# A change to a kernel

A Trainium2 kernel in raw Bass. Each change is traced through the code before it is run; then its result is given, and at the end why.

## The inputs

From the reference program:

~~~python
D_MODEL = 1024
BATCH = 1
SEQ = 256
DEPTH = 1
GRID_W = 64
CTX_LEN = 256
EPS = 1e-6
N_MOD = 6
SGU_WIDTH = 1024
SGU_CHUNK = 128
SGU_GROUPS = 8
SGU_GROUP_DIM = SGU_WIDTH // SGU_GROUPS
GLA_HEADS = 4
GLA_KEY_DIM = D_MODEL // 2
GLA_VAL_DIM = D_MODEL
GLA_HEAD_K = GLA_KEY_DIM // GLA_HEADS
GLA_HEAD_V = GLA_VAL_DIM // GLA_HEADS
GLA_RANK = 16
GLA_GATE_NORMALIZER = 16.0
GLA_CHUNK = 64
D_FF = 2816
CONV_K = 3
IN_SPLITS = (SGU_WIDTH, SGU_WIDTH, GLA_KEY_DIM, GLA_VAL_DIM, D_MODEL, D_MODEL, GLA_KEY_DIM, GLA_VAL_DIM, 2 * GLA_RANK)
D_IN = sum(IN_SPLITS)
OFF_KVG = sum(IN_SPLITS[:6])
DEPTH_2 = 2
N_MIXERS = 2
N_META = 16
GDN_HEADS = 8
GDN_HEAD_DIM = 128
GDN_WIDTH = GDN_HEADS * GDN_HEAD_DIM
GDN_CONV = 4
CHUNK = 64
META_PAD = (-N_META) % CHUNK
SC_WIDTH = D_MODEL
SC_CONV = 3
FFN_CONV = 3
N_LAYERS_A = (DEPTH_2 + 1) // 2
N_LAYERS_B = DEPTH_2 // 2
ALPHA = (2.0 * DEPTH_2) ** 0.25
BETA_INIT = (8.0 * DEPTH_2) ** -0.25
LN_EPS = 1e-5
RMS_EPS = 1e-6
L2_EPS = 1e-6
def setup_inputs(seed=0):
    out = dict(first_inputs(seed))
    for name, value in second_inputs(seed + 1).items():
        if name != "x":
            out[name + "_2"] = value
    return out
def setup_inputs(seed=0):
    import zlib
    import numpy as np
    out = dict(_drawn_inputs(seed))
    spreads = {}
    factors = {'c_ctx': 3.712,
     'b_ada': 4.296,
     'sgu_ln_g': 7.745,
     'sgu_ln_b': 64.0,
     'sgu_b': 3.903,
     'gla_b2': 8.0,
     'gla_norm_g': 4.202,
     'ffn_conv_b': 8.0,
     'a_norm_2': 22.965}
    for name, (base, spread) in spreads.items():
        noise = np.random.default_rng([zlib.crc32(name.encode()), seed]).standard_normal(out[name].shape)
        drawn = base * np.exp(spread * noise) if base else spread * noise
        out[name] = __import__('jax').numpy.asarray(drawn.astype(out[name].dtype))
    for name, factor in factors.items():
        out[name] = (out[name] * factor).astype(out[name].dtype)
    return out
~~~

## The kernel

This version passes the check below. Parts that the changes do not touch are left out, as marked.

~~~python
from contextlib import ExitStack
import numpy as np
import concourse.bass as bass
from concourse import mybir
F32 = mybir.dt.float32
F32R = mybir.dt.float32r
I32 = mybir.dt.int32
ALU = mybir.AluOpType
ACT = mybir.ActivationFunctionType
ds = bass.ds
P = 128
D = 1024
KD = D // P
N1 = 256
META = 16
N2 = META + N1
FF = 2816
KF = FF // P
# ... lines 19 to 24 left out
SLOTS = 4
UB = 8
CHUNKS = [(0, 16), (16, 128), (144, 128)]
# ... lines 28 to 43 left out
UNIT0, TILE0 = {}, {}
_u = _t = 0
for _name, _tiles, _units in LINEARS:
    UNIT0[_name], TILE0[_name] = _u, _t
# ... lines 48 to 56 left out
def bass_two_blocks(nc, a, out):
    ctx = ExitStack()
    with ctx:
        base = nc.sbuf_base + (-nc.sbuf_base) % 64
        where = [base]
        def at(name, shape, offset, dt=F32):
            return nc.alloc_sbuf_tensor_at(name, shape, dt, offset=offset)
# ... lines 64 to 71 left out
        w_hi = sb("w_hi", [P, SLOTS, UB, P], F32R)
        w_lo = sb("w_lo", [P, SLOTS, UB, P], F32R)
# ... lines 74 to 83 left out
        mod = sb("mod", [P, 2, 48])
# ... lines 85 to 88 left out
        gain = sb("gain", [P, 3, KD])
        eps6 = sb("eps6", [P, 2])
        part_sum = sb("part_sum", [P, N2])
# ... lines 92 to 100 left out
        rstd = sb("rstd", [P, 2 * N1])
# ... lines 102 to 104 left out
        sq = sb("sq", [P, KD, N2])
        arena = where[0]
# ... lines 107 to 158 left out
        ucv = at("ucv", [P, KD, N2], arena)
        row_move, row_sq, row_std, row_mean = (at(f"row_{n}", [P, N2], off + 8704 + 1088 * i)
                                               for i, n in enumerate(("move", "sq", "std", "mean")))
        cols = at("cols", [P, 4, 4], off + 8704 + 4352)
# ... lines 163 to 168 stand in the diff
        kr = at("kr", [P, HN, N2], arena)
        sz = at("sz", [P, HN, N2], arena)
        qr = at("qr", [P, HN, N2], arena + 8704)
        ksq = at("ksq", [P, HN, N2], area_s)
# ... lines 173 to 180 left out
        for c in (1, 2):
            o_ = arena + 17408 + 12288 * (c - 1)
            B = {n: at(f"{n}{c}", [P, HN, P], o_ + 4096 * i) for i, n in enumerate(("mt", "tt", "uu"))}
# ... lines 184 to 217 left out
        banks = [ctx.enter_context(nc.psum_tensor(f"bank{i}", [P, 512], F32)) for i in range(8)]
        def sems(names):
            return [sem(n) for n in names.split()]
        landed = [sem(f"landed{i}") for i in range(SLOTS)]
        hi_ready, lo_ready, unit_used, banks_free = sems("hi_ready lo_ready unit_used banks_free")
# ... lines 223 to 232 left out
        part_seq, sum_seq, sum_ready, warm, sq_seq, var_ready, mean_sq = sems("part_seq sum_seq sum_ready warm sq_seq var_ready mean_sq")
# ... lines 234 to 236 left out
        cols_ready, conv_scaled, val_scaled, rows_back, h_scaled = sems(
            "cols_ready conv_scaled val_scaled rows_back h_scaled")
        cx_scaled, v_ready, u_gated, tile_summed = sems("cx_scaled v_ready u_gated tile_summed")
        sq_ready, ms_ready, std_ready, mean_ready, cent_ready, normed = sems(
            "sq_ready ms_ready std_ready mean_ready cent_ready normed")
        split_hi, split_ready = sems("split_hi split_ready")
# ... lines 243 to 262 left out
        og01_ready, og01_hi, og2_ready = sems("og01_ready og01_hi og2_ready")
        stage_done = sem("stage_done")
        taken = {b: sem(f"bank{b}_taken") for b in (0, 1, 4, 5, 6, 7)}
        out_ready, stored = sems("out_ready stored")
# ... lines 267 to 273 stand in the diff
        half0 = (a_hi[:, :, 0:N1], a_lo[:, :, 0:N1])
        half1 = (a_hi[:, :, N1:], a_lo[:, :, N1:])
        def pair_bank(k):
            return banks[4 + k % 4][:, (k // 4) * N1:(k // 4 + 1) * N1]
        COLS0 = {"up1": 0, "b_cx": 2 * KF, "b_b": 2 * KF + 16, "up2": 2 * KF + 24}
# ... lines 279 to 282 left out
        def out_of(name):
            return TILE0[name] + TILES_OF[name] + 4
        GROUP0, GROUPS = UNIT0["w_v"] + SLOTS, 4
        reset = banks[6][:, :]
# ... lines 287 to 292 stand in the diff
            return (pair + 1) * TAPS[i] + (TAPS0[i] + TAPS[i] // 2 - 1)
        def banks_of(pair):
            return 2 * (pair % 4), 2 * (pair % 4) + 1
        def pairs(engine, first, last, step):
# ... lines 297 to 339 left out
        def _(sp):
            def small(dst, src, s):
                sp.dma_start(dst, src).then_inc(s, 16)
            def unit(src, s):
                sp.dma_start(w_raw[:, s], src).then_inc(landed[s], 16)
# ... lines 345 to 348 left out
            for j in range(4):
                if j >= 2:
                    sp.wait_ge(ada_done, j - 1)
                for half in range(2):
                    ks_ = slice(4 * half, 4 * half + 4)
                    sp.dma_start(adab[j % 2][:, ks_], a["w_ada_first"][j][:, ks_]).then_inc(ada_in[j % 2][half], 16)
# ... lines 355 to 366 left out
            def ada_rows(p):
                ring = ADA_RING[p]
                if ring in ADA_RING[:p]:
                    last = max(i for i in range(p) if ADA_RING[i] == ring)
                    sp.wait_ge(row_used, last + 1)
                sp.dma_start(adaw[ring][:], a["w_ada"][p].rearrange("p t d -> p (t d)").rearrange("p (t d) -> p t d", t=2)) \
                    .then_inc(row_in[ring], 16)
            u0 = 0
            for name, parts in STREAMS:
                if parts is None:
                    with sp.Fori(0, 2) as it:
                        for j in range(4):
                            for b, (k0, kn) in enumerate(DOWN_SPLIT):
                                n = 3 * j + b
                                sp.wait_ge(lo_ready, it * 12 + (u0 + n - 3))
                                unit_src = a[name][ds(it * 4 + j, 1), :, k0:k0 + kn] \
                                    .rearrange("o p k m -> (o p) k m")
# ... lines 384 to 389 stand in the diff
                        small(wba[:, :, 0:HN], a["w_ba"][:, :, HN:], gdn_in)
                        small(wba[:, :, 32:], a["w_ba"][:, :, 0:HN], gdn_in)
                        small(sel[:], a["sel"], gdn_in)
                        small(pick[:], a["pick"], gdn_in)
# ... lines 394 to 397 left out
                n = sum(TILES_OF[x_] for x_ in parts)
                first = 0
                if u0 == 0:
                    def slot_units(first_unit, last_unit):
                        for u in range(first_unit, last_unit):
                            sp.wait_ge(lo_ready, u - 3)
                            stream_unit(name, u, u % SLOTS)
                    def group_blocks(g):
                        u = GROUP0 + SLOTS * g
                        for j in range(4):
                            ks_ = slice(2 * j, 2 * j + 2)
                            sp.wait_ge(block_lo, 8 * (g - 1) + 2 * j + 2)
                            sp.dma_start(w_raw[:, :, ks_], a[name][u:u + SLOTS, :, ks_].rearrange("o p k m -> p o k m")) \
                                .then_inc(landed[j], 16)
                    sp.wait_ge(std_ready, 2)
                    sp.wait_ge(ada_done, 3)
# ... lines 414 to 423 left out
                    sp.wait_ge(ada_done, 4)
                    ada_rows(6)
                    sp.wait_ge(w2_clear, 1)
# ... lines 427 to 443 left out
                    sp.wait_ge(kd_ready, 2)
# ... lines 445 to 491 left out
        def _(pe):
# ... lines 493 to 501 left out
            def begin(cols, ops, split, tiles, beside=None):
                for k in range(KD):
                    pe.wait_ge(split_hi, 8 * split + k + 1)
                    for s in range(tiles):
                        tk = cols[s]
                        mm(banks[s][:, tk], w_hi[:, s, k], ops[0][:, k, tk], start=(k == 0), stop=False)
                        mm(banks[s][:, tk], w_lo[:, s, k], ops[0][:, k, tk], start=False, stop=False)
                    pe.wait_ge(split_ready, 8 * split + k + 1)
                    for s in range(tiles):
                        tk = cols[s]
                        ins = mm(banks[s][:, tk], w_hi[:, s, k], ops[1][:, k, tk], start=False, stop=(k == KD - 1))
                        if k == KD - 1:
                            ins.then_inc(unit_used, 1)
                    if beside is not None:
                        beside(k)
            def fill(n):
                for _ in range(n):
                    mm(banks[3][:, 0:P], ident[:], ident[:], start=True, stop=True)
            def lin(name, n, ops, split=None, its=None, tiles=None, beside=None, together=0, first=0):
                u0, t0 = UNIT0[name], TILE0[name]
                if together:
                    pe.wait_ge(lo_ready, u0 + together)
                    pe.wait_ge(banks_free, t0 + together)
                    begin([slice(first, n)] * together, ops, split, together, beside)
                    last = tiles[1] if tiles else SLOTS
                    if together < last:
                        lin(name, n, ops, tiles=(together, last), first=first)
                    if not tiles and its is None:
                        lin(name, n, ops, its=(1, TILES_OF[name] // 4), first=first)
                    return
                def tile(it, s):
                    pe.wait_ge(lo_ready, it * 4 + (u0 + s + 1))
                    pe.wait_ge(banks_free, it * 4 + (t0 + s + 1))
                    m = 0
                    for k in range(KD):
                        if s == 0 and split is not None:
                            pe.wait_ge(split_ready, 8 * split + k + 1)
                        for w_, x_ in ((w_hi, ops[0]), (w_hi, ops[1]), (w_lo, ops[0])):
                            ins = mm(banks[s][:, first:n], w_[:, s, k], x_[:, k, first:n], start=(m == 0), stop=(m == 3 * KD - 1))
                            m += 1
                    ins.then_inc(unit_used, 1)
                if tiles:
                    for t in range(*tiles):
                        tile(t // SLOTS, t % SLOTS)
                    return
                with pe.Fori(*(its or (0, TILES_OF[name] // 4))) as it:
                    for s in range(SLOTS):
                        tile(it, s)
            def up(i, n, ops, split, conv0=0, val0=0, norm=None):
                u0, t0 = UNIT0[f"up{i}"], TILE0[f"up{i}"]
                def tile(bank, s, split=None):
                    m = 0
                    tk = (slice(conv0, n), slice(val0, n))[s % 2]
                    for k in range(KD):
                        if split is not None:
                            pe.wait_ge(split_ready, 8 * split + k + 1)
                        for w_, x_ in ((w_hi, ops[0]), (w_hi, ops[1]), (w_lo, ops[0])):
                            ins = mm(banks[bank][:, tk], w_[:, s, k], x_[:, k, tk], start=(m == 0), stop=(m == 3 * KD - 1))
                            m += 1
                    ins.then_inc(unit_used, 1)
                def pair_of_tiles(pair, p, early=False):
                    conv, val = banks_of(p)
                    s = 2 * (p % 2)
                    pe.wait_ge(lo_ready, pair * 2 + (u0 + 1))
                    if not early:
                        pe.wait_ge(conv_seq, convolved(i, pair - 4))
                    tile(conv, s)
                    pe.wait_ge(lo_ready, pair * 2 + (u0 + 2))
                    if not early:
# ... lines 571 to 584 stand in the diff
                        if t < 6:
                            pe.wait_ge(banks_free, t0 + t - 3)
                        else:
                            pe.wait_ge(std_ready, norm + 1)
                        tile(t, t % SLOTS, split if t == 0 else None)
                        if t == 0:
                            statistics(norm)
                pairs(pe, 4, KF, pair_of_tiles)
            def down(i, n, its=(0, 2), first=0):
                name = f"down{i}"
                u0, t0 = UNIT0[name], TILE0[name]
                with pe.Fori(*its) as it:
                    for j in range(4):
                        pe.wait_ge(banks_free, it * 4 + (t0 + j + 1))
                        m = 0
                        for b, (k0, kn) in enumerate(DOWN_SPLIT):
                            s = (3 * j + b) % 4
                            pe.wait_ge(lo_ready, it * 12 + (u0 + 3 * j + b + 1))
                            for k in range(kn):
                                if j == 0:
                                    pe.wait_ge(g_ready, KF * i + k0 + k + 1)
                                for w_, x_ in ((w_hi, g_hi), (w_hi, g_lo), (w_lo, g_hi)):
                                    ins = mm(banks[j][:, first:n], w_[:, s, k], x_[:, k0 + k, first:n],
                                             start=(m == 0), stop=(m == 3 * KF - 1))
                                    m += 1
                            ins.then_inc(unit_used, 1)
            def claim_tile(i, name, t):
                if t < 4:
                    pe.wait_ge(banks_free, TILE0[name] + t + 1)
                elif t == 7:
                    pe.wait_ge(moved, i - LN0 + 1)
            def down_tiles(j, first, tiles):
                i, name = LN0 + 1, f"down{j}"
                u0 = UNIT0[name]
                for t in tiles:
                    claim_tile(i, name, t)
                    m = 0
                    for b, (k0, kn) in enumerate(DOWN_SPLIT):
                        s = (3 * t + b) % 4
                        pe.wait_ge(lo_ready, u0 + 3 * t + b + 1)
# ... lines 625 to 631 left out
                        ins.then_inc(unit_used, 1)
            def mixer_tiles(i, name, ops, first, tiles, split=None):
                u0 = UNIT0[name]
                for t in tiles:
                    s = t % SLOTS
                    pe.wait_ge(lo_ready, u0 + t + 1)
# ... lines 638 to 656 left out
            def b_cx_tiles():
                u0, t0 = UNIT0["b_cx"], TILE0["b_cx"]
# ... lines 659 to 671 left out
            def b_b_tiles():
                u0, t0 = UNIT0["b_b"], TILE0["b_b"]
# ... lines 674 to 685 left out
            def rms(i):
                pe.wait_ge(part_seq, 9 * (i - RMS_F) + 9)
                mm(banks[5][:, 0:N1], over_d, part_sum[:, 0:N1], start=True, stop=False)
                for t in (3, 7):
                    pe.wait_ge(sq_ready, 8 * i + t + 1)
                    ins = mm(banks[5][:, 0:N1], over_d, sq[:, t, 0:N1], start=False, stop=(t == 7))
                ins.then_inc(ms_ready, 1)
# ... lines 693 to 886 left out
            def output_squares():
                for b in range(2):
                    pe.wait_ge(banks_free, TILE0["oms"] + b + 1)
# ... lines 890 to 906 left out
            lin("w_u", N1, half0, tiles=(0, 1))
            keys(1, (2, 3))
            lin("w_u", N1, half0, tiles=(1, 4))
            states(1)
            lin("w_u", N1, half0, tiles=(4, 8))
            lin("w_r", N1, half0, tiles=(0, 4))
            spatial()
            lin("w_r", N1, half0, tiles=(4, 8))
            outputs()
            lin("w_ga", N1, half0)
            output_squares()
            lin("w_gb", N1, half0)
# ... lines 919 to 927 stand in the diff
                for b in BANKS[name]:
                    if TURN[name, b]:
                        pe.wait_ge(taken[b], TURN[name, b])
            def claimed(name, cols, rows):
                for (heads, dst), b in zip(heads_in(name, cols, rows), BANKS[name]):
# ... lines 933 to 938 left out
            def a_in(first, last):
                lin("a_in", N2, whole2, tiles=(first, last), first=Z0 if first >= 24 else 0)
# ... lines 941 to 945 left out
            def broadcast_g(c):
                c0, cn = CHUNKS[c]
                for heads, dst in claimed(f"g{c}", cn, cn):
                    for i in range(dst.shape[1]):
                        ins = mm(dst[:, i], sel[:, heads.start + i, 0:cn], tok[:, 1, c0:c0 + cn], start=True, stop=True)
                ins.then_inc(stage_done, 1)
            def products(name, c, src):
                c0, cn = CHUNKS[c]
# ... lines 954 to 959 left out
            def by_token(name, c, src):
                c0, cn = CHUNKS[c]
# ... lines 962 to 1243 left out
        def _(act):
# ... lines 1245 to 1249 left out
            def fn(out_, in_, f, **kw):
                return nc.scalar.activation(out_, in_, f, **kw)
            def round_unit(u, s):
                act.wait_ge(landed[s], u * 4 + 16 - 4 * s)
                fn(w_hi[:, s], w_raw[:, s], ACT.Copy).then_inc(hi_ready, 1)
            def lin(name, evac, its=None, after=None):
                u0 = UNIT0[name]
                with act.Fori(*(its or (0, TILES_OF[name] // 4))) as it:
                    for s in range(SLOTS):
                        act.wait_ge(unit_used, it * 4 + (u0 + s + 1))
                        if evac is not None:
                            evac(it * 4 + s, s)
                        round_unit(it * 4 + (u0 + s + 4), s)
                        if after is not None:
                            after(it * 4 + s)
# ... lines 1265 to 1282 left out
            def split(i, dst, src, ready, count, shift=None, first=0):
                for k in range(KD):
                    act.wait_ge(ready, count + k + 1)
                    if shift is None:
                        ins = fn(dst[:, k], src[:, k], ACT.Copy)
                    else:
                        ins = fn(dst[:, k, first:], src[:, k, first:], ACT.Identity, bias=shift(k))
                    ins.then_inc(split_hi, 1)
            def column(name, i):
                return pv[:, PV[name] + i:PV[name] + i + 1]
            def square_after(name):
                def after(t):
                    act.wait_ge(banks_free, t + (TILE0[name] + 5))
                    fn(sq[:, ds(t, 1), 0:N1], x[:, ds(t, 1)], ACT.Square).then_inc(sq_ready, 1)
                return after
            def root(i, n, e):
                act.wait_ge(ms_ready, i + 1)
                c0, c1, bank = {RMS_CTX: (N1, 0, 4), RMS_X: (0, N1, 4)}.get(i, (0, 0, 5))
# ... lines 1301 to 1313 left out
            def modulated(j):
                act.wait_ge(xr_ready, 2 * j + 2)
                for k in (2 * j, 2 * j + 1):
                    act.wait_ge(gain_ready, j + 1)
                    for jj, src in enumerate((xr, ctxt)):
                        ins = fn(a_hi[:, k, jj * N1:(jj + 1) * N1], src[:, k], ACT.Identity, scale=gain[:, jj, k:k + 1],
                                 bias=mod[:, jj, k:k + 1])
# ... lines 1321 to 1444 left out
            for n in range(2):
                fn(mv[:, n, 2:3], mv[:, n, 1:2], ACT.Sqrt, bias=eps6[:, 0:1]).then_inc(vs_std, 1)
# ... lines 1447 to 1456 left out
            for b in range(4):
                act.wait_ge(o_done, b + 1)
                fn(osq[:].rearrange("p h v t -> p (h v) t")[:, b::4], banks[4 + b][:, :].rearrange("p (k t) -> p k t", k=2),
                   ACT.Square).then_inc(osq_ready, 1)
            split(S_GU, half1[0], gu, gated, 0)
            lin("w_ga", lambda t, s: fn(ga[:, ds(t, 1)], banks[s][:, 0:N1].unsqueeze(1), ACT.Sigmoid).then_inc(banks_free, 1))
            for b in range(2):
                act.wait_ge(oms_done, b + 1)
                fn(orstd[:, 2 * b:2 * b + 2], banks[b][:, :].rearrange("p (h t) -> p h t", h=2), ACT.Sqrt,
                   bias=eps6[:, 0:1]).then_inc(ostd_ready, 1)
# ... lines 1467 to 1469 left out
            lin("w_gb", lambda t, s: fn(gb[:, ds(t, 1)], banks[s][:, 0:N1].unsqueeze(1), ACT.Sigmoid).then_inc(banks_free, 1))
            for k in range(KD):
                act.wait_ge(ob_ready, k % 4 + 1)
                if k >= 4:
                    act.wait_ge(split_ready, 8 * S_O + k - 3)
                fn(half0[0][:, k], pair_bank(k), ACT.Copy, scale=column("gla_norm_g", k)).then_inc(split_hi, 1)
            lin("w_br_a", None)
            def round_merged(t):
                act.wait_ge(merged, t + 1)
                fn(half1[0][:, t], pair_bank(t), ACT.Copy).then_inc(split_hi, 1)
            u0 = UNIT0["w_br_b"]
            for t in range(KD):
                act.wait_ge(unit_used, u0 + t + 1)
                if t:
                    round_merged(t - 1)
                if t == KD - 1:
# ... lines 1486 to 1506 stand in the diff
                def value(pair, p):
                    act.wait_ge(unit_used, pair * 2 + (u0 + 2))
                    round_unit(pair * 2 + (u0 + 5), 2 * (p % 2) + 1)
                def activate(pair, p):
                    act.wait_ge(conv_seq, convolved(i, pair) if p < KF - 1 else TAPS0[i] + TAPS[i] * KF)
                    fn(gbuf[:, p % 2, first:n], cbuf[:, p % 4, first:n], f).then_inc(act_done, 1)
                def step(pair, p):
# ... lines 1514 to 1521 stand in the diff
                pairs(act, 2, KF, step)
                round_g(KF - 2, KF - 2)
                activate(KF - 1, KF - 1)
                round_g(KF - 1, KF - 1)
            ffn(0, N1, ACT.Gelu, PV["conv1_w"] + 4 * KF, PV["conv1_b"])
            nc.scalar.preload_act_table(ACT.Sqrt)
            down(0, square_after("down0"))
# ... lines 1529 to 1532 left out
            split(S_H, whole2[0], h, normed, 8)
            u0, t0 = UNIT0["a_in"], TILE0["a_in"]
            def region(p):
                return ((kr, qr, vr)[p // HN])[:, p % HN]
            def tap3(p):
                act.wait_ge(unit_used, u0 + p + 1)
# ... lines 1539 to 1541 left out
                fn(region(p), banks[p % SLOTS][:, 0:N2], ACT.Copy, scale=pv[:, w:w + 1]).then_inc(conv_evac, 1)
            def gate(p):
                act.wait_ge(unit_used, u0 + p + 1)
                if p == 24:
                    act.wait_ge(stage_done, DONE["kt0"])
                    act.wait_ge(banks_free, t0 + 23 + 5)
                fn(sz[:, p - 24, Z0:], banks[p % SLOTS][:, Z0:N2], ACT.Silu).then_inc(banks_free, 1)
            def rounded(p):
                act.wait_ge(unit_used, u0 + p + 1)
                round_unit(u0 + p + 4, p % SLOTS)
            def activated(p):
                act.wait_ge(banks_free, t0 + p + 5)
                fn(region(p), region(p), ACT.Silu).then_inc(conv4_act, 1)
            def squared(p):
# ... lines 1556 to 1558 left out
                fn(ksq[:, p % HN], region(p), ACT.Square).then_inc(ksq_ready, 1)
# ... lines 1560 to 1767 left out
            def round_early(name, heads, ready, view=None):
# ... lines 1769 to 1772 left out
                fn(a3_hi[:, heads, Z0:N01], b[:, o_:o_ + n * (N01 - Z0)].rearrange("p (h t) -> p h t", h=n), ACT.Copy,
                   scale=a_norm).then_inc(og01_hi, 1)
# ... lines 1775 to 1798 left out
            def before_norm(i, name, units, split, late, shifts=None):
                j, u0, tk = i - LN0, UNIT0[name], slice(LN_FROM[i - LN0], N2)
                saved = [0]
                def rounds(t, first, last):
                    for u in range(u0 + units * t + first, u0 + units * t + last):
                        act.wait_ge(unit_used, u + 1)
                        round_unit(u + 4, u % SLOTS)
                def hi(t):
                    act.wait_ge(tile_ready, 8 * j + t + 1)
                    fn(a2_hi[:, t, tk], banks[t][:, tk], ACT.Copy, scale=gains_and_shifts(i)[:, t, 0:1]).then_inc(split_hi, 1)
                def squares(last):
                    for t in range(saved[0], min(saved[0] + 2, last)):
                        act.wait_ge(split_ready, 8 * split + t + 1)
# ... lines 1812 to 1814 left out
                        fn(banks[t][:, tk], banks[t][:, tk], ACT.Square).then_inc(sq_ready, 1)
# ... lines 1816 to 1825 left out
                fn(row_move[:, tk], banks[7][:, tk], ACT.Copy, scale=-4.0).then_inc(move_ready, 1)
# ... lines 1827 to 1837 left out
            def mean_rows(i):
                tk = slice(LN_FROM[i - LN0], N2)
                act.wait_ge(ms_ready, i + 1)
                fn(rstd[:, tk], banks[6][:, tk], ACT.Square).then_inc(mean_sq, 1)
                fn(row_mean[:, tk], banks[6][:, tk], ACT.Copy, scale=-1.0).then_inc(mean_out, 1)
# ... lines 1843 to 1849 left out
            def rows_to_banks(i, n):
                tk = slice(LN_FROM[n - LN0 + 1], N2)
                act.wait_ge(g_ready, KF * i + 20)
                fn(banks[6][:, tk], row_mean[:, tk], ACT.Copy, scale=-1.0)
                fn(banks[7][:, tk], row_std[:, tk], ACT.Copy).then_inc(rows_back, 1)
            def shift(i, t):
                frm = LN_FROM[i - LN0 + 1]
# ... lines 1857 to 1863 stand in the diff
                    fn(conv_d[:, p % 4:p % 4 + 1], b[:, N2 + 1:N2W], ACT.Copy, scale=taps_sum[:, i - 1, ds(pair, 1)])
                    fn(cols[:, p % 4, 0:1], b[:, N2:N2 + 1], ACT.Copy).then_inc(cols_ready, 1)
                    round_unit(pair * 2 + (u0 + 4), 2 * (p % 2))
                def centre(pair, p):
                    if p >= 4:
                        act.wait_ge(act_done, pair + (j0 - 3))
                    act.wait_ge(conv_scaled, pair * 2 + (q0 + 2))
                    fn(cbuf[:, p % 4, val0:N2], banks[banks_of(p)[0]][:, val0:N2], ACT.Identity,
                       scale=pv[:, ds(pair + w_center, 1)]).then_inc(centre_done, 1)
                def round_g(pair, p):
                    act.wait_ge(glu_done, pair + (j0 + 1))
                    fn(g_hi[:, ds(pair, 1), val0:N2], banks[banks_of(p)[1]][:, val0:N2].unsqueeze(1), ACT.Copy) \
                        .then_inc(g_rounded, 1)
                def value(pair, p):
                    act.wait_ge(unit_used, pair * 2 + (u0 + 2))
                    fn(cols[:, p % 4, 2:4], banks[banks_of(p)[1]][:, N2:N2W], ACT.Copy).then_inc(cols_ready, 1)
                    round_unit(pair * 2 + (u0 + 5), 2 * (p % 2) + 1)
                def activate(pair, p):
                    act.wait_ge(conv_seq, convolved(i, pair) if p < KF - 1 else TAPS0[i] + TAPS[i] * KF)
                    fn(gbuf[:, p % 2, val0:N2], cbuf[:, p % 4, val0:N2], ACT.Silu, bias=conv_d[:, p % 4:p % 4 + 1]) \
                        .then_inc(act_done, 1)
                def step(pair, p):
                    columns(pair, p)
                    if p == 0:
                        mean_rows(norm)
                        value(pair, p)
# ... lines 1890 to 1904 left out
            def square_shifted(i):
                for k in range(4):
                    act.wait_ge(cent_ready, k + 1)
                    first = LN_FROM[i - LN0]
                    fn(sq[:, k, first:], h[:, k, first:], ACT.Square).then_inc(sq_ready, 1)
            def square_h(name, first):
                def after(t):
                    act.wait_ge(banks_free, t + (TILE0[name] + 5))
                    fn(sq[:, ds(t, 1), first:], h[:, ds(t, 1), first:], ACT.Square).then_inc(sq_ready, 1)
# ... lines 1914 to 1973 left out
        def _(dve):
# ... lines 1975 to 1996 left out
            def normalise(i, y, n, ops, of, shift, gain, src, by, first=0):
                for k in range(KD + 1):
                    if k < KD:
                        v.scalar_tensor_tensor(y[:, k, first:], src[:, k, first:], gain(k), by, ALU.mult, ALU.mult) \
                            .then_inc(normed, 1)
                    if k:
                        remainder(i, k - 1, ops, of[:, k - 1:k, first:], shift and shift(k - 1), first)
# ... lines 2004 to 2189 left out
            for b in range(4):
                dve.wait_ge(sgu_done, b + 1)
                bias = rows[:, 2].rearrange("p (k t) -> p k t", k=8)[:, b::4].unsqueeze(2).broadcast_to([P, 2, 2, P])
# ... lines 2193 to 2212 left out
            def begin_sum():
                v.memset(part_sum[:], 0.0).then_inc(part_seq, 1)
            def add_to_sum(q, t, s, src):
                if s < 3:
                    dve.wait_ge(part_seq, t + (9 * q + 1))
                    part = part_sum[:, 0:src.shape[-1]].unsqueeze(1)
                    v.tensor_tensor(part, part, src, ALU.add).then_inc(part_seq, 2 if s == 2 else 1)
            def lin(name, take):
                u0 = UNIT0[name]
                with dve.Fori(0, TILES_OF[name] // 4) as it:
                    for s in range(SLOTS):
                        dve.wait_ge(unit_used, it * 4 + (u0 + s + 1))
                        take(it * 4 + s, s)
            def down(name, take):
                u0 = UNIT0[name]
                with dve.Fori(0, 2) as it:
                    for j in range(4):
                        dve.wait_ge(unit_used, it * 12 + (u0 + 3 * j + 3))
                        take(it * 4 + j, j)
            for k in range(KD):
                dve.wait_ge(split_hi, 8 * S_O + k + 1)
                v.scalar_tensor_tensor(half0[1][:, k], pair_bank(k), col("gla_norm_g", k), half0[0][:, k].bitcast(F32),
                                       ALU.mult, ALU.subtract).then_inc(split_ready, 1)
            dve.wait_ge(split_ready, 8 * S_O + 8)
            u0 = UNIT0["w_br_a"]
            for t in range(KD):
                dve.wait_ge(unit_used, u0 + t + 1)
                v.tensor_tensor(pair_bank(t), banks[t % SLOTS][:, 0:N1], ga[:, t], ALU.mult).then_inc(banks_free, 1)
            u0, t0 = UNIT0["w_br_b"], TILE0["w_br_b"]
            for t in range(KD + 1):
                if t < KD:
                    dve.wait_ge(unit_used, u0 + t + 1)
                    v.tensor_tensor(gb[:, t], banks[t % SLOTS][:, 0:N1], gb[:, t], ALU.mult).then_inc(banks_free, 1)
                if t:
                    dve.wait_ge(split_hi, 8 * S_MERGED + t)
                    v.tensor_tensor(half1[1][:, t - 1], pair_bank(t - 1), half1[0][:, t - 1].bitcast(F32), ALU.subtract) \
                        .then_inc(split_ready, 1)
                if t < KD:
                    dve.wait_ge(banks_free, t0 + t + 5)
                    v.tensor_tensor(pair_bank(t), gb[:, t], pair_bank(t), ALU.add).then_inc(merged, 1)
            def residual(i, name, j):
                def take(t, s):
                    v.scalar_tensor_tensor(x[:, ds(t, 1)], banks[s][:, 0:N1].unsqueeze(1), mod[:, 0, ds(t + j * KD, 1)],
                                           x[:, ds(t, 1)], ALU.mult, ALU.add).then_inc(banks_free, 1)
                    if s < 3:
                        dve.wait_ge(sq_ready, t + (8 * i + 1))
# ... lines 2259 to 2268 stand in the diff
                link(v.tensor_tensor(taps_sum[:, i], pv[:, w0:w0 + KF], pv[:, w0 + KF:w0 + 2 * KF], ALU.add))
                v.tensor_tensor(taps_sum[:, i], taps_sum[:, i], pv[:, w0 + 2 * KF:w0 + 3 * KF], ALU.add)
            def ffn(i, n, taps, first=0):
                j0, half = KF * i, len(taps) // 2
                def tap(m, pair, p):
                    w, to, frm = taps[m]
                    dst = to(cbuf[:, p % 4, 0:n])
                    v.scalar_tensor_tensor(dst, frm(banks[banks_of(p)[0]][:, 0:n]), pv[:, ds(pair + w, 1)], dst,
                                           ALU.mult, ALU.add).then_inc(conv_seq, 1)
                def glu(pair, p):
                    dve.wait_ge(act_done, pair + (j0 + 1))
                    val = banks[banks_of(p)[1]][:, first:n]
                    v.tensor_tensor(val, gbuf[:, p % 2, first:n], val, ALU.mult).then_inc(glu_done, 1)
                def rest(pair, p):
                    dve.wait_ge(g_rounded, pair + (j0 + 1))
                    jj = ds(pair, 1)
                    v.tensor_tensor(g_lo[:, jj, first:n], banks[banks_of(p)[1]][:, first:n].unsqueeze(1),
                                    g_hi[:, jj, first:n].bitcast(F32), ALU.subtract).then_inc(g_ready, 1)
                def step(pair, p):
                    seq = first_half(i, pair - 1)
                    for m in range(half):
# ... lines 2290 to 2292 left out
                        if p < KF:
                            if m == 0:
                                dve.wait_ge(centre_done, pair + (j0 + 1))
# ... lines 2296 to 2317 left out
                dve.wait_ge(g_ready, j0 + KF)
# ... lines 2319 to 2328 left out
            hx = h[:, :, META:]
# ... lines 2330 to 2335 left out
            t0 = TILE0["a_in"]
# ... lines 2337 to 2572 left out
            def outputs(name, i, c, squares):
                c0, cn = CHUNKS[c]
# ... lines 2575 to 2606 left out
            def scaled(src, heads, tk):
# ... lines 2608 to 2649 left out
            def add_to_h(i, name, units):
                j, u0, t0 = i - LN0, UNIT0[name], TILE0[name]
# ... lines 2652 to 2721 left out
            def after(n):
                dve.wait_ge(dve_seq, n)
            def before_norm(i, name, units, split, late):
                j, u0, t0, first = i - LN0, UNIT0[name], TILE0[name], LN_FROM[i - LN0]
# ... lines 2726 to 2797 left out
            def statistics(i):
# ... lines 2799 to 2801 left out
                link(v.scalar_tensor_tensor(var, var, 1e-5, rstd[:, tk], ALU.add, ALU.subtract))
# ... lines 2803 to 2809 left out
            def h_less_mean(i, k):
                nk = slice(LN_FROM[i - LN0 + 1], N2)
                return mark(v.tensor_tensor(h[:, k, nk], h[:, k, nk], banks[6][:, nk], ALU.subtract))
            def h_times_std(i, k, n):
                nk = slice(LN_FROM[i - LN0 + 1], N2)
                after(n)
                v.scalar_tensor_tensor(h[:, k, nk], banks[7][:, nk], gains_and_shifts(i)[:, k, 0:1], h[:, k, nk],
                                       ALU.mult, ALU.mult).then_inc(h_scaled, 1)
            def normed_h(i, n):
                dve.wait_ge(rows_back, n)
                marks = [h_less_mean(i, k) for k in range(KD)]
# ... lines 2821 to 2827 stand in the diff
                    return banks[banks_of(p)[1]][:, val0:N2]
                def conv_mean(pair, p):
                    dve.wait_ge(cols_ready, pair * 2 + (c0 + 1))
                    less_mean(conv_of(p), cols[:, p % 4, 0:1]).then_inc(conv_scaled, 1)
                def conv_std(pair, p):
                    dve.wait_ge(conv_scaled, pair * 2 + (q0 + 1))
                    times_std(conv_of(p)).then_inc(conv_scaled, 1)
                def val_mean(pair, p):
                    dve.wait_ge(cols_ready, pair * 2 + (c0 + 2))
                    less_mean(val_of(p), cols[:, p % 4, 2:3]).then_inc(val_scaled, 1)
                def val_std(pair, p):
                    dve.wait_ge(val_scaled, pair * 2 + (q0 + 1))
                    times_std(val_of(p)).then_inc(val_scaled, 1)
                def tap(m, pair, p):
                    w, to, frm = taps[m]
                    dst = to(cbuf[:, p % 4, 0:N2])
                    v.scalar_tensor_tensor(dst, frm(banks[banks_of(p)[0]][:, 0:N2]), pv[:, ds(pair + w, 1)], dst,
                                           ALU.mult, ALU.add).then_inc(conv_seq, 1)
                def first_tap(pair, p):
                    dve.wait_ge(centre_done, pair + (j0 + 1))
# ... lines 2848 to 2851 left out
                def glu(pair, p):
                    dve.wait_ge(val_scaled, pair * 2 + (q0 + 2))
                    dve.wait_ge(act_done, pair + (j0 + 1))
                    v.scalar_tensor_tensor(val_of(p), val_of(p), cols[:, p % 4, 3:4], gbuf[:, p % 2, val0:N2],
                                           ALU.add, ALU.mult).then_inc(glu_done, 1)
                def rest(pair, p):
                    dve.wait_ge(g_rounded, pair + (j0 + 1))
                    jj = ds(pair, 1)
                    v.tensor_tensor(g_lo[:, jj, val0:N2], val_of(p).unsqueeze(1), g_hi[:, jj, val0:N2].bitcast(F32),
                                    ALU.subtract).then_inc(g_ready, 1)
# ... lines 2862 to 2896 left out
            c0, u_done = COLS0["b_cx"], {}
# ... lines 2898 to 2935 left out
            c0 = COLS0["b_b"]
# ... lines 2937 to 2977 left out
    pair = [t for j in range(KF) for t in (j, KF + j)]
# ... lines 2979 to 3038 left out
~~~

## The check

Each version is built for the chip and then run in the instruction-level simulator with its race detector on. The run must end, and the outputs must be finite and agree with the reference within bounds. A version can fail by a data race, a semaphore race, a deadlock, NaN or inf, wrong values, a read of memory that it has not written, or a refusal by the build. The simulator fills memory that was never written with NaN and refuses most reads of bytes that still belong to an earlier tile. The race detector takes semaphore waits and drains, with what follows from them, as order. Queue order serves between TensorE's matmuls and transposes, except in the row-tile case below; on another engine it does not order a compute instruction's write after an earlier compute instruction's read, whatever the distance. It also counts as data races, when nothing orders them, two engines on one PSUM bank and 32-partition quadrant, reads included; two matmuls from different row tiles of one tiling mode into one bank and quadrant; and two Pool instructions in which different Q7 cores both read or both write the same 16 partitions, the cores being counted from each operand's start partition. A wait on an engine's compute instruction covers its earlier compute instructions. Most reads of SBUF or PSUM bytes last written under another tensor's name are refused, padding included.

## Change 1, to the kernel above

~~~diff
--- before.py
+++ after.py
@@ -163,6 +163,8 @@
         conv_d = at("conv_d", [P, 4], off + 8704 + 4352 + 64)
         u_hi = at("u_hi", [P, KD, N2], arena + 8704, F32R)
         u_lo = at("u_lo", [P, KD, N2], arena + 17408, F32R)
+        n_hi = at("n_hi", [P, KD, N1 + 2], arena + 61440, F32R)
+        n_lo = at("n_lo", [P, KD, N1 + 2], arena + 69696, F32R)
         N2W = N2 + 2
         a2_hi = at("a2_hi", [P, KD, N2W], area_a, F32R)
         a2_lo = at("a2_lo", [P, KD, N2W], area_a + 8768, F32R)
@@ -267,7 +269,7 @@
         RMS_CTX, RMS_X, RMS_F, RMS_END, LN0 = 0, 1, 2, 3, 4
         LN_SUMS = 18
         LN_FROM = (Z0, B1, B2, B3)
-        S_X, S_GU, S_O, S_MERGED, S_F, S_H, S_ON, S_LN0, S_LN1, S_U, S_LN2 = range(11)
+        S_X, S_GU, S_O, S_MERGED, S_N, S_F, S_H, S_ON, S_LN0, S_LN1, S_U, S_LN2 = range(12)
         whole = (a_hi, a_lo)
         whole2 = (a2_hi[:, :, 0:N2], a2_lo[:, :, 0:N2])
         wide2 = (a2_hi, a2_lo)
@@ -287,6 +289,10 @@
         whole_chunks = [banks[7][:, 0:8 * HG].rearrange("p (h c) -> p h c", h=HG), dec[:, 1]]
         TAPS = [8, 2, 2]
         TAPS0 = [0, 8 * KF, 10 * KF]
+        def scaled_before(i):
+            return 2 * KF * (i - 1) + 2
+        def normed_in(k):
+            return banks[6 + k % 2][:, 0:N1]
         def first_half(i, pair):
             return (2 * pair + 1) * (TAPS[i] // 2) + TAPS0[i]
         def convolved(i, pair):
@@ -384,6 +390,7 @@
                                 sp.dma_start(w_raw[:, n % 4, 0:kn], unit_src).then_inc(landed[n % 4], 16)
                     if name == "down0":
                         sp.wait_ge(split_ready, 8 * S_F + 8)
+                        sp.wait_ge(unit_used, UNIT0["up0"] + 2)
                         small(h[:, :, 0:META], a["meta"], h_in)
                         small(levels[:], a["levels"], gdn_in)
                         sp.wait_ge(wba_clear, 1)
@@ -571,14 +578,35 @@
                         pe.wait_ge(g_ready, pair + (KF * i - 3))
                     tile(val, s + 1)
                 if norm is None:
-                    pe.wait_ge(lo_ready, u0 + 3)
-                    pe.wait_ge(banks_free, t0 + 3)
-                    begin([slice(conv0, n), slice(val0, n), slice(conv0, n)], ops, split, 3)
-                    pe.wait_ge(lo_ready, u0 + 4)
-                    pe.wait_ge(banks_free, t0 + 4)
-                    tile(3, 3)
-                    for p in range(2, 4):
-                        pair_of_tiles(p, p, True)
+                    for t in range(2):
+                        pe.wait_ge(lo_ready, u0 + t + 1)
+                        pe.wait_ge(banks_free, t0 + t + 1)
+                        for k in range(KD):
+                            if t == 0 and k == KD - 1:
+                                rms(RMS_F)
+                            if t == 0:
+                                pe.wait_ge(split_ready, 8 * S_N + k + 1)
+                            for m, (w_, x_) in enumerate(((w_hi, n_hi), (w_hi, n_lo), (w_lo, n_hi))):
+                                ins = mm(banks[t][:, 0:N1 + 2], w_[:, t, k], x_[:, k], start=(k == 0 and m == 0),
+                                         stop=(k == KD - 1 and m == 2))
+                        ins.then_inc(unit_used, 1)
+                    for k in range(KD):
+                        pe.wait_ge(split_hi, 8 * split + k + 1)
+                        for t in range(2, 5):
+                            if k == 0:
+                                pe.wait_ge(lo_ready, u0 + t + 1)
+                                if t < 4:
+                                    pe.wait_ge(banks_free, t0 + t + 1)
+                            mm(banks[t][:, 0:n], w_hi[:, t % SLOTS, k], ops[0][:, k], start=(k == 0), stop=False)
+                            mm(banks[t][:, 0:n], w_lo[:, t % SLOTS, k], ops[0][:, k], start=False, stop=False)
+                        pe.wait_ge(split_ready, 8 * split + k + 1)
+                        for t in range(2, 5):
+                            ins = mm(banks[t][:, 0:n], w_hi[:, t % SLOTS, k], ops[1][:, k], start=False, stop=(k == KD - 1))
+                            if k == KD - 1:
+                                ins.then_inc(unit_used, 1)
+                    pe.wait_ge(lo_ready, u0 + 6)
+                    tile(5, 1)
+                    pair_of_tiles(3, 3, True)
                 else:
                     for t in range(8):
                         pe.wait_ge(lo_ready, u0 + t + 1)
@@ -919,9 +947,7 @@
             lin("w_br_a", N1, half1, S_GU)
             lin("w_br_b", N1, half0, S_O)
             lin("w_o", N1, half1, S_MERGED)
-            rms(RMS_F)
-            fill(12)
-            up(0, N1, half0, S_F)
+            up(0, N1, half1, S_F)
             down(0, N1)
             rms(RMS_END)
             def claim(name):
@@ -1486,21 +1512,37 @@
                     round_merged(t)
                 round_unit(u0 + t + 4, t % SLOTS)
             nc.scalar.preload_act_table(ACT.Sqrt)
-            lin("w_o", None, after=square_after("w_o"))
+            fn(n_hi[:, :, N1:], mod[:, 0, 24:32].unsqueeze(2).broadcast_to([P, KD, 2]), ACT.Copy)
+            def square_and_scale(t):
+                act.wait_ge(banks_free, t + (TILE0["w_o"] + 5))
+                fn(sq[:, ds(t, 1), 0:N1], x[:, ds(t, 1)], ACT.Square).then_inc(sq_ready, 1)
+                fn(n_hi[:, ds(t, 1), 0:N1], x[:, ds(t, 1)], ACT.Copy, scale=gain[:, 2, ds(t, 1)]).then_inc(split_hi, 1)
+            lin("w_o", None, after=square_and_scale)
             root(RMS_F, N1, 0)
-            split(S_F, half0[0], h[:, :, 0:N1], normed, 0, lambda k: mod[:, 0, 24 + k:25 + k])
+            act.wait_ge(unit_used, UNIT0["up0"] + 1)
+            round_unit(UNIT0["up0"] + 4, 0)
+            for k in range(KD):
+                act.wait_ge(normed, k + 1)
+                fn(half1[0][:, k], normed_in(k), ACT.Identity, bias=mod[:, 0, 24 + k:25 + k]).then_inc(split_hi, 1)
+                if k == 2:
+                    act.wait_ge(unit_used, UNIT0["up0"] + 2)
+                    round_unit(UNIT0["up0"] + 5, 1)
             def ffn(i, n, f, w_center, bias, first=0):
                 u0, j0 = UNIT0[f"up{i}"], KF * i
                 nc.scalar.preload_act_table(f)
                 def centre(pair, p):
-                    act.wait_ge(unit_used, pair * 2 + (u0 + 1))
+                    if p:
+                        act.wait_ge(unit_used, pair * 2 + (u0 + 1))
+                    else:
+                        act.wait_ge(conv_scaled, 2)
                     if p >= 4:
                         act.wait_ge(act_done, pair + (j0 - 3))
                     kw = {"scale": pv[:, ds(pair + w_center, 1)]}
                     if bias is not None:
                         kw["bias"] = pv[:, ds(pair + bias, 1)]
                     fn(cbuf[:, p % 4, first:n], banks[banks_of(p)[0]][:, first:n], ACT.Identity, **kw).then_inc(centre_done, 1)
-                    round_unit(pair * 2 + (u0 + 4), 2 * (p % 2))
+                    if p:
+                        round_unit(pair * 2 + (u0 + 4), 2 * (p % 2))
                 def round_g(pair, p):
                     act.wait_ge(glu_done, pair + (j0 + 1))
                     fn(g_hi[:, ds(pair, 1), first:n], banks[banks_of(p)[1]][:, first:n].unsqueeze(1), ACT.Copy).then_inc(g_rounded, 1)
@@ -1514,8 +1556,8 @@
                     centre(pair, p)
                     if p >= 2:
                         round_g(pair - 2, p - 2)
-                    value(pair, p)
                     if p >= 1:
+                        value(pair, p)
                         activate(pair - 1, p - 1)
                 for p in range(2):
                     step(p, p)
@@ -1857,7 +1899,7 @@
                 act.wait_ge(h_scaled, 8 * (i - LN0) + t + 1)
                 fn(h[:, t, frm:], h[:, t, frm:], ACT.Identity, bias=gains_and_shifts(i)[:, t, 1:2]).then_inc(shifted, 1)
             def ffn_normed(i, norm, conv0, val0, w_center):
-                u0, j0, q0 = UNIT0[f"up{i}"], KF * i, 2 * KF * (i - 1)
+                u0, j0, q0 = UNIT0[f"up{i}"], KF * i, scaled_before(i)
                 def columns(pair, p):
                     act.wait_ge(unit_used, pair * 2 + (u0 + 1))
                     b = banks[banks_of(p)[0]]
@@ -2259,10 +2301,49 @@
                         add_to_sum(i - RMS_F, t, s, sq[:, ds(t, 1), 0:N1])
                 begin_sum()
                 return take
-            hx = h[:, :, 0:N1]
-            lin("w_o", residual(RMS_F, "w_o", 2))
+            def scaled_rest(t):
+                dve.wait_ge(split_hi, 8 * S_N + t + 1)
+                v.scalar_tensor_tensor(n_lo[:, t, 0:N1], x[:, t], gain[:, 2, t:t + 1], n_hi[:, t, 0:N1].bitcast(F32),
+                                       ALU.mult, ALU.subtract).then_inc(split_ready, 1)
+            u0 = UNIT0["w_o"]
+            grown = banks[4][:, 0:N1]
+            dve.wait_ge(split_ready, 8 * S_MERGED + KD)
+            v.memset(grown, 0.0).then_inc(part_seq, 1)
+            for t in range(KD):
+                dve.wait_ge(unit_used, u0 + t + 1)
+                v.scalar_tensor_tensor(x[:, t], banks[t % SLOTS][:, 0:N1], mod[:, 0, t + 16:t + 17], x[:, t],
+                                       ALU.mult, ALU.add).then_inc(banks_free, 1)
+                if t == 1:
+                    dve.wait_ge(split_hi, 8 * S_N + 1)
+                    v.tensor_tensor(n_lo[:, :, N1:], mod[:, 0, 24:32].unsqueeze(2).broadcast_to([P, KD, 2]),
+                                    n_hi[:, :, N1:].bitcast(F32), ALU.subtract)
+                if t:
+                    scaled_rest(t - 1)
+                if t % 4 < 3:
+                    dve.wait_ge(sq_ready, 8 * RMS_F + t + 1)
+                    dve.wait_ge(part_seq, t + 1)
+                    v.tensor_tensor(part_sum[:, 0:N1] if t == KD - 2 else grown, grown, sq[:, t, 0:N1], ALU.add) \
+                        .then_inc(part_seq, 2 if t % 4 == 2 else 1)
+            scaled_rest(KD - 1)
             inverse(RMS_F, N1)
-            normalise(S_F, hx, N1, half0, hx, lambda k: mod[:, 0, 24 + k:25 + k], lambda k: gain[:, 2, k:k + 1], x, rstd[:, 0:N1])
+            for k in range(KD + 1):
+                if k < KD:
+                    if k > 1:
+                        dve.wait_ge(split_ready, 8 * S_F + k - 1)
+                    v.scalar_tensor_tensor(normed_in(k), x[:, k], gain[:, 2, k:k + 1], rstd[:, 0:N1], ALU.mult, ALU.mult) \
+                        .then_inc(normed, 1)
+                if k:
+                    dve.wait_ge(split_hi, 8 * S_F + k)
+                    v.scalar_tensor_tensor(half1[1][:, k - 1], normed_in(k - 1), mod[:, 0, 23 + k:24 + k],
+                                           half1[0][:, k - 1].bitcast(F32), ALU.add, ALU.subtract).then_inc(split_ready, 1)
+            for t, scaled in enumerate((conv_scaled, val_scaled)):
+                dve.wait_ge(unit_used, UNIT0["up0"] + t + 1)
+                tile = banks[t][:, 0:N1]
+                v.tensor_copy(cols[:, t, 0:1], banks[t][:, N1:N1 + 1])
+                v.tensor_tensor(tile, tile, rstd[:, 0:N1], ALU.mult).then_inc(scaled, 1)
+                dve.wait_ge(scaled, 1)
+                v.tensor_scalar(tile, tile, cols[:, t, 0:1], None, ALU.add).then_inc(scaled, 1)
+            dve.wait_ge(val_scaled, 2)
             v.memset(wba[:], 0.0).then_inc(wba_clear, 1)
             for i in range(2):
                 w0 = PV["conv2_w"] + 3 * KF * i
@@ -2821,7 +2902,7 @@
                 for k in range(KD):
                     h_times_std(i, k, marks[k])
             def ffn_normed(i, norm, taps, conv0, val0):
-                j0, q0, c0 = KF * i, 2 * KF * (i - 1), COLS0[f"up{i}"]
+                j0, q0, c0 = KF * i, scaled_before(i), COLS0[f"up{i}"]
                 def conv_of(p):
                     return banks[banks_of(p)[0]][:, conv0:N2]
                 def val_of(p):
~~~

### Trace

1. The diff, hunk by hunk:
   - `n_hi`/`n_lo`: [P, 8, 258] F32R at arena+61440 and arena+69696.
   - `S_N` is inserted as 4; the later split numbers rise by one.
   - `scaled_before(i)` and `normed_in(k)` (banks 6 and 7).
   - SP adds a `unit_used` wait before the DMA into `h`.
   - PE `up` with `norm is None`: tiles 0-1 on n, tiles 2-4 interleaved, then tile 5, then pair 3; `rms` moves inside tile 0.
   - PE call site: standalone `rms` and `fill(12)` go, the operand becomes `half1`.
   - ACT: n_hi tail, `square_and_scale`, two early `round_unit` calls, the S_F split from banks; `centre` and `value` change for p = 0; `q0` changes.
   - DVE: w_o loop written out with `grown` in bank 4, `scaled_rest`, the banked normalise, scaling of banks 0 and 1 using `cols`; `q0` changes.

2. Layout. 8*258*4 = 8256 bytes, and 61440+8256 = 69696, so n_hi and n_lo abut and end at arena+77952. What else lies there is in omitted lines. Printed guards exist: SP waits `unit_used` up0+2 before `h`, DVE waits `val_scaled` 2 before `wba`, and ACT waits up0+2 at k == 2 before any `cbuf` or `g_hi` write.

3. Numbering. w_o uses S_MERGED = 3, reaching 32 on `split_hi` and `split_ready`. ACT adds 8 in `square_and_scale` and DVE adds 8 in `scaled_rest`, reaching 40. S_F = 5 then runs 41 to 48 on both, and S_H starts from 48. `normed` still gets 8 before `split(S_H, ..., normed, 8)`. Counts agree.

4. n_hi tail. Can ACT write it while an older tenant is read? The loop before it reads `merged` up to 8 through `round_merged(t)`, and DVE's last `gb` read carries that increment. The write of mod[24:32] is omitted; the printed DVE code from S_O onwards holds no such write, so if DVE wrote it, the write precedes `merged` and is covered. The same holds for gain[:, 2], read by ACT after `banks_free`. DVE reads the n_hi tail after `split_hi` 33, a later ACT instruction, so it is covered. Its n_lo tail precedes `scaled_rest(0)`, whose increment is the first `split_ready` wait of PE's tile 0. All 258 columns of each k are therefore written under their own names.

5. DVE w_o loop and `part_seq`. memset gives 1; t=0 waits 1, gives 2; t=1 waits 2, gives 3; t=2 waits 3, gives 5; t=4 waits 5, gives 6; t=5 waits 6, gives 7; t=6 waits 7, gives 9 and writes `part_sum`. `rms(RMS_F)` waits for 9 and adds sq rows 3 and 7 itself. The later `begin_sum` gives 10, matching 9*1+1. Values and counts both hold.
   `grown` is in bank 4, last used by pair_bank(0) and pair_bank(4). DVE first waits `split_ready` 32, after every ACT read and DVE remainder of them. During w_o ACT touches only SBUF and PE only banks 0-3. Each add has one PSUM input, which the Trainium skill's PSUM page requires of VectorE.

6. x and n rows. ACT waits `banks_free` TILE0+t+5, the increment on DVE's write of x[:, t]. `scaled_rest(t)` waits `split_hi` 32+t+1, which ACT issues after that. At t=0 DVE waits `sq_ready` 17, and ACT needs only the t=0 `banks_free`. At t=7 `scaled_rest(6)` runs; `scaled_rest(7)` follows the loop. No cycle appears.

7. PE tiles 0 and 1. Tile 0 waits `banks_free` t0+1, the freeing of w_o tile 4 in bank 0. ACT's w_o loop rounded units through up0+3, so `lo_ready` u0+1 to u0+4 can be met. At k=7, `rms` waits `part_seq` 9 and `sq_ready` 24, neither needing tile 0. Bank 5's merged data was consumed before w_o, and the accumulation in bank 0 is in another bank, so its written bits survive. Tile 1 needs nothing from split S_F.

8. Could ACT and PE block each other? ACT does root (after `ms_ready`), waits up0+1, rounds unit 4 into slot 0, and then starts S_F. PE reaches up0+1 without S_F. PE's k=0 in the three-tile loop needs `lo_ready` u0+5, now supplied. At k=2 ACT waits up0+2, available from tile 1, and rounds unit 5; PE asks for u0+6 only after the loop. Then centre(1) waits u0+3 and rounds unit 6, value(1) waits u0+4 and rounds unit 7, centre(2) waits u0+5 and rounds unit 8. Units 4 and 5 are not rounded twice, since `if p` and `if p >= 1` skip them. No deadlock.

9. S_F through banks 6 and 7. k=0 writes bank 6, k=1 bank 7; remainder 0 waits S_F's first `split_hi`. The k=2 write waits the first S_F `split_ready`, so both readers of bank 6 are finished. Meanwhile ACT can be only on bank 7. Middle k=5: bank 7 is rewritten after the fourth `split_ready`, remainder 3, while ACT is at k=4 in bank 6. Last remainder k=8 uses mod[31:32], right for row 7. Each remainder has one PSUM input. `half1` was last read by w_o matmuls, and ACT has waited up0+1 before writing it.

10. Banks 4 to 7 on PE. Tile 4 has no `banks_free` wait: is bank 4 free? Its last reader is the t=6 add, within `part_seq` 9, awaited by `rms` earlier on PE. Bank 5 is read by root before any S_F `split_hi`. Pair 3 writes banks 6 and 7 after PE waited the eighth S_F `split_ready`. Closed by those waits.

11. Post-scaling. Tile 0 holds W(x·gain) in 0:256 and W·shift in column 256; times rstd plus that column equals W(x·gain·rstd + shift), matching tiles 2 onward. `tensor_copy` into cols is followed by a multiply incrementing `scaled`; the wait for 1 covers both before the add. The Trainium skill's VectorE page warns that same-engine read-after-write needs a semaphore, and it is present. The [P,1] scalar is fp32 and legal. `cols` sits at off+13056; its neighbours are omitted.
    ACT's centre(0) waits `conv_scaled` 2 and DVE waits `val_scaled` 2 before leaving, so taps and glu see finished banks 0 and 1. Only DVE touches them meanwhile.

12. Counters afterwards. `conv_scaled` and `val_scaled` are 2 before up1: q0 = 2, and for i=2, 46 = 2+44. Both ACT and DVE take `scaled_before(i)`. `rstd` is complete after `inverse`, and its next writer, root of RMS_END, comes far behind these reads.

13. Weighing. No printed line gives a race, a cycle or a wrong term. The riskiest new access is tile 4 into bank 4 without a `banks_free` wait, closed by `pe.wait_ge(part_seq, ...)` in `rms`. What remains open is the placement of n_hi/n_lo and `cols` against unseen tenants. The forecast is that the version passes.

Verdict before the run: it passes the check (chance of passing: 82 in 100).

### Result

The version passed the check.

## Why change 1 passed

A near version failed with a data race:

~~~text
PsumBankConflict: PSUM bank conflict (core 0): Activation READ(bank6) and the earlier DVE WRITE(bank6) both use PSUM bank 6, partitions 0-31, and nothing orders them: the earlier instruction is DVE instruction #309 and engine Activation is only synchronized with DVE instructions through #308.
[cut]
~~~

From that version to this one:

~~~diff
--- before.py
+++ after.py
@@ -293,5 +293,5 @@
             return 2 * KF * (i - 1) + 2
         def normed_in(k):
-            return banks[6 + k % 4 // 2][:, (k % 2) * N1:(k % 2 + 1) * N1]
+            return banks[6 + k % 2][:, 0:N1]
         def first_half(i, pair):
             return (2 * pair + 1) * (TAPS[i] // 2) + TAPS0[i]
@@ -2340,6 +2340,6 @@
                 dve.wait_ge(unit_used, UNIT0["up0"] + t + 1)
                 tile = banks[t][:, 0:N1]
+                v.tensor_copy(cols[:, t, 0:1], banks[t][:, N1:N1 + 1])
                 v.tensor_tensor(tile, tile, rstd[:, 0:N1], ALU.mult).then_inc(scaled, 1)
-                v.tensor_copy(cols[:, t, 0:1], banks[t][:, N1:N1 + 1])
                 dve.wait_ge(scaled, 1)
                 v.tensor_scalar(tile, tile, cols[:, t, 0:1], None, ALU.add).then_inc(scaled, 1)
~~~

The weakest place is the S_F pass, where DVE fills PSUM rows that ACT reads. ACT waits only for its own row, `act.wait_ge(normed, k + 1)`, while DVE writes row k+1 before it waits for ACT. `banks[6 + k % 2]` puts those rows in different banks. A bank is refilled only after `dve.wait_ge(split_ready, 8 * S_F + k - 1)`, which follows ACT's read and DVE's remainder of row k-2.

The near version put rows 0 and 1 in the two halves of bank 6. ACT's read of row 0 was then unordered with DVE's write of row 1. The message fits: ACT is synchronized through #308 and the write is #309. Which rows these are is likely, since it does not name them. The deciding rule is in the check and on the Trainium skill's PSUM page: two engines on one bank and quadrant collide even at disjoint columns, and the page measured this as an error on the chip.

The other difference closes a second fault, which the printed message does not report: the copy into `cols` stood after the multiply carrying the increment, so `dve.wait_ge(scaled, 1)` did not cover it before the add read it. With the copy first, the wait covers both. The skill's VectorE page names such a semaphore as one thing that removes a stale same-engine read.

The trace in hindsight. The forecast was right. Step 9 decided it, by tracing bank 6 against bank 7 and the `split_ready` wait; step 11 closed the copy.

Three side claims are false or go too far.
- Step 6, "ACT needs only the t=0 `banks_free`": `lin` first waits `unit_used` and, in `round_unit`, `landed`.
- Step 7, "consumed before w_o": w_o's tile 0 waits for that split k by k, so bank 5 may still be read by the split during w_o, in any case before `rms`.
- Step 11, "its neighbours are omitted": `row_mean` ends at off+13056, where the 64-byte `cols` starts, and `conv_d` follows at off+13120.

Step 2's placement of `n_hi`/`n_lo` and step 4's writer of `mod` rested on left-out lines; the pass settles both for the simulator.

To carry over. When a producer on one engine runs a row ahead of a consumer on another through PSUM, check that consecutive rows use different banks, not halves of one. Check also that a semaphore meant to cover a same-engine read is carried by the instruction that wrote the bytes, by a later compute instruction or drain of that engine, or by an instruction, on that engine or another, that waits or drains already order after the write.
